# A change to a kernel

A Trainium2 kernel in raw Bass. Each change is traced through the code before it is run; then its result is given, and at the end why.

## The inputs

From the reference program:

~~~python
D_MODEL = 1024
BATCH = 1
SEQ = 256
DEPTH = 1
N_MIXERS = 4
HEAD_DIM = 64
N_Q_HEADS = D_MODEL // HEAD_DIM
N_KV_HEADS = 4
GQA_GROUP = N_Q_HEADS // N_KV_HEADS
ATTN_Q_DIM = N_Q_HEADS * HEAD_DIM
ATTN_KV_DIM = N_KV_HEADS * HEAD_DIM
ATTN_IN_DIM = ATTN_Q_DIM + 2 * ATTN_KV_DIM
SWA_WINDOW = 128
SWA_BLOCK = 128
MOBA_BLOCK = 256
MOBA_TOP_K = 3
MOBA_Q_CHUNK = 64
GLA_HEADS = 4
GLA_KEY_DIM = D_MODEL // (2 * GLA_HEADS)
GLA_VAL_DIM = D_MODEL // GLA_HEADS
GLA_GATE_RANK = 16
GLA_GATE_TEMP = 16.0
GLA_IN_DIM = 2 * GLA_HEADS * GLA_KEY_DIM + 2 * GLA_HEADS * GLA_VAL_DIM + GLA_GATE_RANK
HGRN_EXPAND = 128
HGRN_HEADS = D_MODEL // HGRN_EXPAND
HGRN_KEY_DIM = HGRN_EXPAND
HGRN_VAL_DIM = D_MODEL // HGRN_HEADS
HGRN_IN_DIM = 4 * D_MODEL
LIN_CHUNK = 64
D_FF = ((8 * D_MODEL + 3 * 256 - 1) // (3 * 256)) * 256
RMS_EPS = 1e-6
DEPTH_2 = 2
N_EVEN = (DEPTH_2 + 1) // 2
N_ODD = DEPTH_2 // 2
A_WIDTH = D_MODEL // 2
A_HEADS = 4
A_HEAD_DIM = A_WIDTH // A_HEADS
C_NOPE = 64
def setup_inputs(seed=0):
    out = dict(first_inputs(seed))
    for name, value in second_inputs(seed + 1).items():
        if name != "x":
            out[name + "_2"] = value
    return out
def setup_inputs(seed=0):
    import zlib
    import numpy as np
    out = dict(_drawn_inputs(seed))
    spreads = {}
    factors = {'norm_mix': 3.932,
     'norm_ffn': 3.049,
     'ab_norm_2': 3.131,
     'ab_head_g_2': 8.0,
     'ab_v_g_2': 6.694,
     'ab_bs_2': 6.406,
     'c_norm_2': 8.0,
     'c_q_g_2': 8.0,
     'c_kv_g_2': 8.0,
     'ffn_norm_2': 2.67,
     'final_norm_2': 2.84}
    for name, (base, spread) in spreads.items():
        noise = np.random.default_rng([zlib.crc32(name.encode()), seed]).standard_normal(out[name].shape)
        drawn = base * np.exp(spread * noise) if base else spread * noise
        out[name] = __import__('jax').numpy.asarray(drawn.astype(out[name].dtype))
    for name, factor in factors.items():
        out[name] = (out[name] * factor).astype(out[name].dtype)
    return out
~~~

## The kernel

This version passes the check below. Parts that the changes do not touch are left out, as marked.

~~~python
import math
from contextlib import ExitStack
import concourse.bass as bass
from concourse import mybir
F32 = mybir.dt.float32
F32R = mybir.dt.float32r
I32 = mybir.dt.int32
ALU = mybir.AluOpType
ACT = mybir.ActivationFunctionType
AX = mybir.AxisListType.X
P = 128
SEQ = 256
NT = SEQ // P
DM = 1024
KT = DM // P
EPS = 1e-6
# ... lines 17 to 30 left out
QL, KVL = 384, 256
# ... lines 32 to 37 left out
SLOTS = 4
SLOT = 2048
class Chunk:
    def __init__(self, index, slot, use, prev, shape):
        self.index, self.slot, self.use, self.prev, self.shape = index, slot, use, prev, shape
# ... lines 43 to 46 left out
    at = [0]
    sched = {}
    def add(phase, shape, slot=None):
# ... lines 50 to 73 left out
    at[0] = 0
# ... lines 75 to 99 left out
def build(nc, t_in, out):
    sched, n_chunks, plain_slot = weight_schedule()
    order = [c for phase in sched.values() for c in phase]
    ctx = ExitStack()
    with ctx:
# ... lines 105 to 107 left out
        w_hi = [sb(f"w_hi{s}", [P, SLOT], F32R) for s in range(SLOTS)]
        w_lo = [sb(f"w_lo{s}", [P, SLOT], F32R) for s in range(SLOTS)]
        def view(ring, ch):
            k, n = ch.shape
            return ring[ch.slot][:, 0:k * n].rearrange("p (k n) -> p k n", k=k)
        x_res = sb("x_res", [P, NT, DM])
        x_norm = sb("x_norm", [P, NT, DM])
        xT_hi = sb("xT_hi", [P, NT, KT, P], F32R)
        xT_lo = sb("xT_lo", [P, NT, KT, P], F32R)
        gain = sb("gain", [P, 2, DM])
        ff_hi = [sb(f"ff_hi{i}", [P, 2, SEQ], F32R) for i in range(2)]
        ff_lo = [sb(f"ff_lo{i}", [P, 2, SEQ], F32R) for i in range(2)]
# ... lines 120 to 129 left out
        ssq = sb("ssq", [P, NT, 2])
        mean_sq = sb("mean_sq", [P, NT])
        rstd = sb("rstd", [P, NT])
        var = sb("var", [P, NT])
        rsq = sb("rsq", [P, NT])
        minus_half = sb("minus_half", [P, 16])
# ... lines 136 to 160 left out
        squares = take(P, NT, DM)
# ... lines 162 to 211 left out
        both_gains = take(P, DM)
        used[0] = num_at
        ab_junk = take(P, NT, DM)
# ... lines 215 to 219 left out
        g4 = x_norm[0:AH, 0, :].rearrange("p (k t) -> p k t", k=4)
        g_am = x_norm[0:AH, 1, :].rearrange("p (k t) -> p k t", k=4)
        g_nM = x_norm[0:AH, 0, 0:2 * SEQ].rearrange("p (d t) -> p d t", d=2)
# ... lines 223 to 246 left out
        c_tmp = take(P, 2 * SEQ)
        c_csT = take(P, 2 * NT * P).rearrange("p (w t j a i) -> p w t j a i", w=2, t=NT, j=4, a=2)
        c_R = x_norm[:, 0, 0:512]
        c_of = x_norm[:, 0, 512:1024]
        c_rdx = x_norm[:, 1, 0:512].rearrange("p (t h e) -> p t h e", t=NT, h=4)
# ... lines 252 to 258 stand in the diff
            "act_chain dve_chain pool_chain ab_uh ab_ul ab_r2_ready ab_rc_ready ab_diag_ready ab_R_psum ab_scaled "
            "warm_ready gain_rows_loaded gain_cols_psum gain_cols_ready "
            "head1_loaded head2_loaded head_t head_xh head_xl swa_rb_ready swa_R_psum swap_ready "
            "ff1_sg ff1_h ff1_t ff1_hi ff1_lo ff2_t ff2_relu ff2_h ff2_hi ff2_lo "
            "swa_q_ready swa_k_ready swa_v_ready swa_scores swa_biased swa_nmax swa_probs swa_pt_psum "
            "swa_pt_ready swa_o_psum swa_o_ready swa_oT_psum swa_oh_ready swa_ol_ready "
# ... lines 265 to 272 left out
            "out_stored"
# ... lines 274 to 276 left out
        ffn_phases = ("ffn2a", "ffn2b")
# ... lines 278 to 280 left out
        phase_of_norm = {1: "swa_out", 2: "ffn1", 4: "ab_out", 5: "ffn2a", 6: "c_out", 7: "ffn2b"}
        additions = {n: i for i, n in enumerate(phase_of_norm)}
        LATENTS = ((0, 1), (0, 0), (1, 1), (1, 0))
        LAT_COLS = (slice(0, QL), slice(QL, QL + KVL))
        LAT_TILES = (slice(0, 3), slice(3, 5))
# ... lines 286 to 290 left out
        SWAP_BANK = (5, 2)
        norm_order = [(n, t) for n in range(8) for t in range(NT)]
        xn_order = [(n, t) for n in (0, 1, 3, 2, 4, 5, 6, 7) for t in range(NT)]
        turn = {nt: i + 1 for i, nt in enumerate(norm_order)}
        DEFERRED = (4, 6)
        UNSCALED = (2, 3, 4, 5, 6)
# ... lines 297 to 302 stand in the diff
            return 2 * xn_order.index((n, t)) + 1 + j - 2 * NT
        def quarter(first, second, t, q):
            i = 4 * t + q
            return S[(first, second)[i % 2]], i // 2 + 1
        def quarter_bank(q):
            return bank[q][:, 0:2 * P]
# ... lines 309 to 312 left out
        def mixed(ch, e, cols):
            return view(w_raw, ch).rearrange("p k (h e) -> p k h e", e=e)[:, :, :, cols]
# ... lines 315 to 321 left out
        def raw_values(ch):
            return mixed(ch, CN + CV, slice(CN, CN + CV))
        def raw_nope(ch):
            return mixed(ch, CN + CV if ch.shape[0] == 2 else CD, slice(0, CN))
        def raw_rope(ch):
            return mixed(ch, CD, slice(CN, CD))
# ... lines 328 to 338 left out
        def _(sp):
            sp.dma_start(x_res[:, 0], t_in["x"][0, 0:P]).then_inc(S["x0_loaded"], 16)
            def small_inputs():
                sp.dma_start(pos_i[:], t_in["positions_2"][0].rearrange("(t p) -> p t", p=P),
                              allow_slow_non_contiguous=True).then_inc(S["pos_loaded"], 16)
                sp.dma_start(sinks[:], t_in["swa_sinks"].broadcast_to([P, NQH])).then_inc(S["sinks_loaded"], 16)
                sp.dma_start(prows[0:40, :], t_in["ab_conv_2"][0].rearrange("j (f c) -> (j f) c", c=P)).then_inc(S["small_loaded"], 16)
                sp.dma_start(prows[40:44, :], t_in["ab_head_g_2"][0].rearrange("(f c) -> f c", c=P)).then_inc(S["small_loaded"], 16)
                sp.dma_start(prows[44:48, :], t_in["ab_v_g_2"][0].rearrange("(f c) -> f c", c=P)).then_inc(S["small_loaded"], 16)
                sp.dma_start(gate_b[:], t_in["ab_gate_b_2"][0].rearrange("(a b) -> a b", b=1),
                              allow_slow_non_contiguous=True).then_inc(S["small_loaded"], 16)
                sp.dma_start(ws[:], t_in["ab_ws_2"][0].rearrange("g t s -> t g s")).then_inc(S["ws_loaded"], 16)
                sp.dma_start(bs_all[:],
                              t_in["ab_bs_2"].broadcast_to([P, BG, P])).then_inc(S["ws_loaded"], 16)
            def load(ch, src, it=0, stride=0):
                if ch.prev is not None:
                    sp.wait_ge(S["lo_done"], ch.prev + 1 + it * stride)
                sp.dma_start(view(w_raw, ch), src).then_inc(loaded[ch.slot], 16)
# ... lines 357 to 363 left out
            for i, ch in zip((5, 4, 0, 1, 2, 3), sched["swa_in"]):
                if ch.index == 0:
                    for q, done in enumerate((S["head_loaded"], S["head1_loaded"], S["head2_loaded"], loaded[ch.slot])):
                        k = slice(2 * q, 2 * q + 2)
                        sp.dma_start(view(w_raw, ch)[:, k], cols(w, i * CW, CW)[:, k]).then_inc(done, 16)
                    sp.dma_start(x_res[:, 1], t_in["x"][0, P:SEQ]).then_inc(S["x1_loaded"], 16)
# ... lines 370 to 383 left out
            with sp.Fori(0, N1 - 3) as it:
# ... lines 385 to 400 left out
            def squared_relu(layer):
# ... lines 402 to 405 left out
                with sp.Fori(0, N2 // 2 - 1) as it:
# ... lines 407 to 414 left out
            for i, ch in enumerate(sched["c_in"]):
                at, half = ((QL, KVL + CR), (0, QL))[i // 2], slice(4 * (i % 2), 4 * (i % 2) + 4)
                load(ch, cols(w, *at)[:, half])
            for i, ch in enumerate(sched["c_ukv"]):
                load(ch, cols(t_in["c_w_ukv_2"][0], i * DM, DM))
            for i, ch in enumerate(sched["c_uq"]):
                load(ch, cols(t_in["c_w_uq_2"][0], i * 4 * CD, 4 * CD))
            w = by_rows(t_in["c_w_out_2"][0])
            for i, ch in enumerate(sched["c_out"]):
# ... lines 424 to 433 stand in the diff
        @block.gpsimd
        def _(pool):
            chain = [0]
            def step(ins):
                chain[0] += 1
                ins.then_inc(S["pool_chain"], 1)
                pool.wait_ge(S["pool_chain"], chain[0])
            def load_gain(n):
                src = norm_gain[n].rearrange("(a d) -> a d", a=1).broadcast_to([P, DM])
                pool.dma_start(gain[:, n % 2], src).then_inc(S["gain_loaded"], 16)
            def norm(*order):
                for n, t in order:
                    pool.wait_ge(S["ssq_ready"], half_turn(n, t, 1))
                    step(pool.tensor_scalar(mean_sq[:, t:t + 1], ssq[:, t, 0:1], ssq[:, t, 1:2], EPS, ALU.add, ALU.add))
                    pool.tensor_tensor(rstd[:, t:t + 1], mean_sq[:, t:t + 1], minus_half[:, 0:1],
                                       ALU.pow).then_inc(S["rstd_ready"], 1)
            pool.memset(minus_half[:], -0.5)
# ... lines 451 to 453 left out
            pool.wait_ge(S["x1_loaded"], 16)
# ... lines 455 to 462 left out
            norm((0, 0), (0, 1))
            pool.wait_ge(S["rstd_ready"], NT)
            pool.tensor_copy(swa_rb, rstd[:].unsqueeze(2).broadcast_to([P, NT, P])).then_inc(S["swa_rb_ready"], 1)
            def next_gain(n):
                pool.wait_ge(S["xn_ready"], xn_turn(n, 1, 1))
# ... lines 468 to 483 left out
            for t in range(NT):
                pool.wait_ge(S["ssq_ready"], half_turn(2, t, 1))
                step(pool.tensor_scalar(ab_var[:, t:t + 1], ssq[:, t, 0:1], ssq[:, t, 1:2], EPS, ALU.add, ALU.add))
                step(pool.tensor_scalar(ab_ev[:, t:t + 1], ab_var[:, t:t + 1], EPS, 0.0, ALU.mult, ALU.add))
                pool.tensor_tensor(ab_r2[:, t:t + 1], ab_var[:, t:t + 1], minus_half[:, 0:1], ALU.pow).then_inc(S["ab_r2_ready"], 1)
            for t in range(NT):
                pool.wait_ge(S["ssq_ready"], half_turn(3, t, 1))
                step(pool.tensor_scalar(ab_m[:, t:t + 1], ab_ssq[:, t, 0:1], ab_ssq[:, t, 1:2], 0.0, ALU.add, ALU.add))
                step(pool.tensor_scalar(ab_me[:, t:t + 1], ab_m[:, t:t + 1], ab_ev[:, t:t + 1], 0.0, ALU.add, ALU.add))
                pool.tensor_tensor(ab_rc[:, t:t + 1], ab_me[:, t:t + 1], minus_half[:, 0:1], ALU.pow).then_inc(S["ab_rc_ready"], 1)
            next_gain(2)
            next_gain(3)
            pool.wait_ge(S["mm_done"], sched["ab_in"][3].index + 1)
# ... lines 497 to 506 left out
            def group_rstd(sumsq, ready, count=1, at=slice(0, 8)):
                pool.wait_ge(S[sumsq], count)
                step(pool.tensor_scalar(ab_ms[:, at], ab_ss[:, at], 1.0 / P, EPS, ALU.mult, ALU.add))
                pool.tensor_tensor(ab_rs[:, at], ab_ms[:, at], minus_half[:, at], ALU.pow).then_inc(S[ready], 1)
# ... lines 511 to 516 left out
            for p in range(2):
                group_rstd("h_sumsq", "h_rstd", p + 1, slice(4 * p, 4 * p + 4))
# ... lines 519 to 522 left out
            for t in range(NT):
                pool.wait_ge(S["ssq_ready"], half_turn(5, t, 1))
                step(pool.tensor_scalar(c_var[:, t:t + 1], ssq[:, t, 0:1], ssq[:, t, 1:2], EPS, ALU.add, ALU.add))
                step(pool.tensor_scalar(c_ev[:, t:t + 1], c_var[:, t:t + 1], EPS, 0.0, ALU.mult, ALU.add))
                pool.tensor_tensor(c_r[:, t:t + 1], c_var[:, t:t + 1], minus_half[:, 0:1], ALU.pow).then_inc(S["c_var_ready"], 1)
            for i, (t, j) in enumerate(LATENTS):
                pool.wait_ge(S["c_ssq"], i + 1)
                step(pool.tensor_scalar(c_ms[:, t, j:j + 1], c_ss[:, t, j:j + 1], c_ev[:, t:t + 1], 0.0, ALU.add, ALU.add))
                pool.tensor_tensor(c_rs[:, t, j:j + 1], c_ms[:, t, j:j + 1], minus_half[:, 0:1], ALU.pow).then_inc(S["c_rstd"], 1)
            for n in range(QUADS):
                pool.wait_ge(S["c_rden_ready"], n + 1)
# ... lines 534 to 540 stand in the diff
            def step(ins):
                chain[0] += 1
                ins.then_inc(S["act_chain"], 1)
                act.wait_ge(S["act_chain"], chain[0])
            act.dma_start(gain_rows[:], t_in["norm_mix"][0].rearrange("(k c) -> k c", c=P)).then_inc(S["gain_rows_loaded"], 16)
            split = [0]
            def high(ch, it=0, stride=0):
                act.wait_ge(loaded[ch.slot], 16 * (ch.use + 1) + it * (16 if stride else 0))
                if ch.prev is not None:
                    act.wait_ge(S["mm_done"], ch.prev + 1 + it * stride)
                act.activation(view(w_hi, ch), view(w_raw, ch), ACT.Copy).then_inc(S["hi_done"], 1)
            def high_half(ch, half):
                if half == 0:
                    act.wait_ge(loaded[ch.slot], 16 * (ch.use + 1))
                    act.wait_ge(S["mm_done"], ch.prev + 1)
                ins = act.activation(view(w_hi, ch)[:, half], view(w_raw, ch)[:, half], ACT.Copy)
                if half:
                    ins.then_inc(S["hi_done"], 1)
# ... lines 559 to 562 left out
            def sum_squares(n, t, js=(0, 1)):
                for j in js:
                    if n == 0:
                        act.wait_ge(S[("x0_loaded", "x1_loaded")[t]], 16)
                    elif n == 3:
                        act.wait_ge(S["xn_ready"], xn_turn(2, t, j))
                        act.activation(squares[:, t, HALF_D[j]], x_res[:, t, HALF_D[j]], ACT.Square, scale=DM ** -0.5,
                                       accum_out=ab_ssq[:, t, j:j + 1]).then_inc(S["ssq_ready"], 1)
                        continue
                    else:
                        act.wait_ge(S["resid_ready"], 4 * additions[n] + 2 * t + j + 1)
                    if turn[n, t] > 1 and j == 0:
                        act.wait_ge(S["ssq_ready"], half_turn(n, t, 0) - 1)
                    aside = (ab_junk if n == 2 else squares if n in UNSCALED else x_norm)[:, t, HALF_D[j]]
                    act.activation(aside, x_res[:, t, HALF_D[j]], ACT.Square, scale=DM ** -0.5,
                                   accum_out=ssq[:, t, j:j + 1]).then_inc(S["ssq_ready"], 1)
            def transposed_high(n, t, halves=(0, 1)):
                for half in halves:
                    act.wait_ge(S["t_psum"], 4 * n + 2 * t + half + 1)
                    act.activation(xT_hi[:, t, 4 * half:4 * half + 4, :].rearrange("p k c -> p (k c)"),
                                   bank[2 * t + half][:], ACT.Copy).then_inc(S["xTh_ready"], 1)
# ... lines 584 to 597 left out
            def scaled_high(t, q):
                act.wait_ge(*quarter("head_t", "t_psum", t, q))
                for i in range(2):
                    k = 2 * q + i
                    last = act.activation(xT_hi[:, t, k, :], quarter_bank(q)[:, i * P:(i + 1) * P], ACT.Copy,
                                          scale=gain_cols[:, k:k + 1])
                last.then_inc(quarter("head_xh", "xTh_ready", t, q)[0], 1)
            def head_high(ch, at, ready, done):
                act.wait_ge(ready, 16)
                act.activation(view(w_hi, ch)[:, at], view(w_raw, ch)[:, at], ACT.Copy).then_inc(done, 1)
# ... lines 608 to 622 left out
            act.wait_ge(S["mm_done"], c[0].index + 1)
            act.wait_ge(S["rstd_ready"], NT)
# ... lines 625 to 628 left out
            def swa_probabilities(g):
                act.wait_ge(S["swa_nmax"], g + 1)
                for j in range(4):
                    h = 4 * g + j
                    for t, (a, b) in enumerate(SWA_PARTS):
                        s = swa_s[:, g % 2, j, a:b]
                        act.activation(s, s, ACT.Exp, bias=swa_nm[:, t, h:h + 1],
                                       accum_out=swa_sum[:, t, h:h + 1]).then_inc(S["swa_probs"], 1)
            def swa_transposed(g):
                for u in range(3):
                    act.wait_ge(S["swa_pt_psum"], 3 * g + u + 1)
                    act.activation(swa_pT[:, g % 2, 4 * u:4 * u + 4, :].rearrange("p a b -> p (a b)"),
                                   bank[SWA_PT_BANK[g][u]][:], ACT.Copy).then_inc(S["swa_pt_ready"], 1)
                    if u == 1 and g >= 1:
                        swa_operand(g - 1)
            def swa_operand(g):
                act.wait_ge(S["swa_oT_psum"], g + 1)
                act.activation(xT_hi[:, :, 2 * g:2 * g + 2, :], bank[3][:].rearrange("p (t k c) -> p t k c", t=NT, k=2),
                               ACT.Copy).then_inc(S["swa_oh_ready"], 1)
# ... lines 648 to 665 left out
            def silu_gate(ch, i, it=0):
                act.wait_ge(S["mm_done"], ch.index + 1 + 3 * it)
                act.activation(ff_act[:], bank[0][:].rearrange("p (a b) -> p a b", a=2),
                               ACT.Silu).then_inc(S["ff1_sg"], 1)
            def hidden_high(i, it=0, buf=0):
                act.wait_ge(S["ff1_h"], i + 1 + it)
                act.activation(ff_hi[buf][:], ff_h[:], ACT.Copy).then_inc(S["ff1_hi"], 1)
            def first_hidden_high(transposed, count, ready):
                act.wait_ge(S[transposed], count)
                act.activation(ff_hi[0][:], bank[2][:].rearrange("p (a b) -> p a b", a=2), ACT.Copy).then_inc(S[ready], 1)
# ... lines 676 to 700 left out
            def plain_high(t):
                for half in range(2):
                    act.wait_ge(S["t_psum"], 4 * 2 + 2 * t + half + 1)
                    act.activation(uT_hi[:, t, 4 * half:4 * half + 4, :].rearrange("p k c -> p (k c)"),
                                   bank[2 * t + half][:], ACT.Copy).then_inc(S["ab_uh"], 1)
            def scaled_high(t, half):
                act.wait_ge(S["ab_scaled"], 2 * t + half + 1)
                act.activation(xT_hi[:, t, 4 * half:4 * half + 4, :].rearrange("p k c -> p (k c)"),
                               bank[2 * t + half][:], ACT.Copy).then_inc(S["xTh_ready"], 1)
            def mixing_values(i):
                ch = c[i]
                act.wait_ge(S["mm_done"], ch.index + 1)
# ... lines 713 to 717 left out
            def spatial_values(i):
                ch = c[2 + i]
                act.wait_ge(S["mm_done"], ch.index + 1)
# ... lines 721 to 747 left out
            act.wait_ge(S["mm_done"], c[3].index + 1)
            high_upto(c[6].index + 1)
            act.wait_ge(S["small_loaded"], 64)
            act.wait_ge(S["mm_done"], c[4].index + 1)
# ... lines 752 to 764 left out
            for i in range(4):
                ch = c[5 + i]
                act.wait_ge(S["mm_done"], ch.index + 1)
                act.activation(ab_pad[:, 2 * i:2 * i + 2, 2:2 + SEQ], pairs(5 + i), ACT.Copy).then_inc(S["qk_padded"], 1)
# ... lines 769 to 773 left out
            def gating_u(i):
                ch = c[9 + i]
                act.wait_ge(S["mm_done"], ch.index + 1)
                act.activation(ab_u[:, 2 * i:2 * i + 2, :], pairs(9 + i), ACT.Gelu_apprx_tanh).then_inc(S["u_ready"], 1)
            def output_gate(i):
                ch = c[11 + i]
                act.wait_ge(S["mm_done"], ch.index + 1)
# ... lines 781 to 788 left out
            def numerators(h):
                for d in range(2):
                    act.wait_ge(S["num_psum"], 2 * h + d + 1)
                    act.activation(ab_num[:, d, h], bank[4 + d][:, 0:2 * (AD + 1)].rearrange("p (t v) -> p t v", t=NT),
                                   ACT.Copy).then_inc(S["num_ready"], 1)
            def full_high(j):
                act.wait_ge(S["ab_full"], j + 1)
                k = ab_slot[j]
                act.activation(xT_hi[:, :, k, :], ab_cv[:, j, :].rearrange("p (t c) -> p t c", t=NT),
                               ACT.Copy).then_inc(S["ab_hi"], 1)
# ... lines 799 to 801 left out
            act.activation(ab_em.rearrange("p d t h -> p t d h"), ab_t[:, :, 2:4, :], ACT.Exp, scale=-1.0).then_inc(S["g_em_ready"], 1)
# ... lines 803 to 827 left out
            def relu_square(f, ch, i, buf, it=0):
                act.wait_ge(S["mm_done"], ch.index + 1 + 4 * it)
                if not (f == 0 and i == 0):
                    act.wait_ge(S["ff2_lo"], N2 * f + i + 2 * it)
                act.activation(ff_act[:], bank[buf][:].rearrange("p (a b) -> p a b", a=2), ACT.Relu).then_inc(S["ff2_relu"], 1)
                act.wait_ge(S["ff2_relu"], N2 * f + i + 1 + 2 * it)
                act.activation(ff_hi[buf][:], ff_act[:], ACT.Square).then_inc(S["ff2_hi"], 1)
            def squared_relu(f, after):
                c = sched[ffn_phases[f]]
                act.wait_ge(S["mm_done"], c[0].index + 1)
# ... lines 838 to 870 left out
            def latent_squares(i):
# ... lines 872 to 874 left out
                else:
                    act.wait_ge(S["mm_done"], sched["c_in"][(3, 1)[j]].index + 1)
# ... lines 877 to 879 left out
                act.activation(x_norm[:, t, a], bank[4 + 2 * t + 1 - j][:, 0:a.stop - a.start], ACT.Square,
                               scale=(QL, KVL)[j] ** -0.5, accum_out=c_ss[:, t, j:j + 1]).then_inc(S["c_ssq"], 1)
            def latent_high(i):
                act.wait_ge(S["c_t_psum"], i + 1)
                t, k, src = latent_psum(i)
                act.activation(xT_hi[:, t, k, :], src, ACT.Copy).then_inc(S["c_xh"], 1)
            def high_values(ch):
                act.wait_ge(loaded[ch.slot], 16 * (ch.use + 1))
                act.wait_ge(S["mm_done"], ch.prev + 1)
                act.activation(headed(value_part(w_hi, ch), CV), raw_values(ch), ACT.Copy).then_inc(S["c_vh"], 1)
            def high_keys(ch):
                act.activation(headed(nope_part(w_hi, ch), CN), raw_nope(ch), ACT.Copy).then_inc(S["hi_done"], 1)
                split[0] += 1
            def high_queries(ch):
                act.wait_ge(loaded[ch.slot], 16 * (ch.use + 1))
                act.wait_ge(S["mm_done"], ch.prev + 1)
                act.activation(headed(nope_part(w_hi, ch), CN), raw_nope(ch), ACT.Copy)
                act.activation(headed(rope_part(w_hi, ch), CR), raw_rope(ch), ACT.Copy).then_inc(S["hi_done"], 1)
                split[0] += 1
            def values(count, i, t):
                act.wait_ge(S["c_v_psum"], count)
                act.activation(c_v[:, t, i * 512:(i + 1) * 512], bank[V_BANK[i][t]][:], ACT.Copy).then_inc(S["c_v_ready"], 1)
            def query_tiles(n):
                act.wait_ge(S["c_qn_psum"], n + 1)
                act.activation(c_qn[:, 2 * n:2 * n + 2, :].rearrange("p a b -> p (a b)"), bank[QN_BANK[n]][:],
                               ACT.Copy, scale=-SCALE).then_inc(S["c_qn_ready"], 1)
            def rope_raw(j):
                act.wait_ge(S["mm_done"], sched["c_uq"][2 * j + 1].index + 1)
                act.activation(c_raw[:, j], bank[QR_BANK[j]][:], ACT.Copy).then_inc(S["c_raw_ready"], 1)
# ... lines 909 to 921 left out
            act.activation(c_cs.rearrange("p a b -> p (a b)"), bank[1][:], ACT.Copy, scale=-SCALE).then_inc(S["c_cs_ready"], 1)
# ... lines 923 to 935 left out
            act.activation(c_kr, bank[4][:, 0:SEQ], ACT.Copy).then_inc(S["c_krT_ready"], 1)
# ... lines 937 to 940 left out
            def probabilities(p):
# ... lines 942 to 944 left out
                for e in range(2):
                    h = 2 * p + e
                    for t in range(NT):
                        at = slice(t * SEQ, (t + 1) * SEQ)
                        act.activation(c_p[:, p % 2, e, at], bank[score_bank(p, e)][:, at], ACT.Exp, scale=-1.0,
                                       bias=c_nm[:, p, e, t:t + 1], accum_out=c_sum[:, t, h:h + 1]).then_inc(S["c_probs"], 1)
            def denominators(n):
# ... lines 952 to 954 left out
                act.activation(c_R, bank[1][:], ACT.Copy).then_inc(S["c_R_ready"], 1)
            def output_high(n):
                act.wait_ge(S["c_of_ready"], n + 1)
                act.activation(xT_hi[:, :, 2 * n:2 * n + 2, :], features(c_of), ACT.Copy).then_inc(S["c_oh"], 1)
# ... lines 959 to 968 left out
            high_upto(o[2].index + 1)
            output_high(QUADS - 1)
            high_upto(o[3].index + 1)
            for ch in o[:2]:
                high_upto(ch.index + 1 + SLOTS)
            c = sched["ffn2b"]
# ... lines 975 to 981 stand in the diff
            def step(ins):
                chain[0] += 1
                ins.then_inc(S["dve_chain"], 1)
                dve.wait_ge(S["dve_chain"], chain[0])
            dve.memset(warm, 0.0).then_inc(S["warm_ready"], 1)
            split = [0]
            def low(ch, it=0, stride=0):
                dve.wait_ge(S["hi_done"], ch.index + 1 + it * stride)
                dve.tensor_tensor(view(w_lo, ch), view(w_raw, ch), view(w_hi, ch).bitcast(F32),
                                  ALU.subtract).then_inc(S["lo_done"], 1)
            def low_half(ch, half):
                if half == 0:
                    dve.wait_ge(S["hi_done"], ch.index + 1)
                ins = dve.tensor_tensor(view(w_lo, ch)[:, half], view(w_raw, ch)[:, half],
                                        view(w_hi, ch)[:, half].bitcast(F32), ALU.subtract)
                if half:
                    ins.then_inc(S["lo_done"], 1)
# ... lines 999 to 1002 left out
            def normalise(n, t, dst):
                dve.wait_ge(S["gain_loaded"], 16 * n)
                dve.wait_ge(S["rstd_ready"], rstd_turn[n, t])
                for d in HALF_D:
                    dve.scalar_tensor_tensor(out=dst[:, t, d], in0=x_res[:, t, d], scalar=rstd[:, t:t + 1],
                                             in1=gain[:, n % 2, d], op0=ALU.mult, op1=ALU.mult).then_inc(S["xn_ready"], 1)
            def transposed_low(n, t, halves=(0, 1)):
                for half in halves:
                    dve.wait_ge(S["xTh_ready"], 4 * n + 2 * t + half + 1)
                    k = slice(4 * half, 4 * half + 4)
# ... lines 1013 to 1015 left out
            def add_residual(n, t, js=(0, 1)):
                for j in js:
                    d = HALF_D[j]
                    if (t, j) == (1, 1):
                        dve.wait_ge(S["mm_done"], sched[phase_of_norm[n]][-1].index + 1)
                    else:
                        dve.wait_ge(S["acc_done"], 3 * additions[n] + 2 * t + j + 1)
                    if n == 4:
                        ins = dve.scalar_tensor_tensor(out=x_res[:, t, d], in0=x_res[:, t, d], scalar=ab_r2[:, t:t + 1],
                                                       in1=bank[4 + 2 * t + j][:], op0=ALU.mult, op1=ALU.add)
                    elif n - 1 in DEFERRED:
                        ins = dve.scalar_tensor_tensor(out=x_res[:, t, d], in0=bank[4 + 2 * t + j][:], scalar=rsq[:, t:t + 1],
                                                       in1=x_res[:, t, d], op0=ALU.mult, op1=ALU.add)
                    else:
                        ins = dve.tensor_tensor(x_res[:, t, d], x_res[:, t, d], bank[4 + 2 * t + j][:], ALU.add)
                    ins.then_inc(S["resid_ready"], 1)
# ... lines 1032 to 1042 left out
            def gained(n, t, j):
                d = HALF_D[j]
                dve.wait_ge(S["gain_loaded"], 16 * n)
                dve.wait_ge(S["resid_ready"], 4 * additions[n] + 2 * t + j + 1)
                dve.tensor_tensor(x_norm[:, t, d], x_res[:, t, d], gain[:, n % 2, d], ALU.mult).then_inc(S["xn_ready"], 1)
# ... lines 1048 to 1059 left out
            def squared_factor(n):
                for t in range(NT):
                    dve.wait_ge(S["ssq_ready"], half_turn(n, t, 1))
                    step(dve.tensor_scalar(var[:, t:t + 1], ssq[:, t, 0:1], ssq[:, t, 1:2], EPS, ALU.add, ALU.add))
                step(dve.reciprocal(rsq[:], var[:]))
            def rope_angles():
                dve.wait_ge(S["pos_loaded"], 16)
# ... lines 1067 to 1116 left out
            dve.wait_ge(S["mm_done"], c[1].index + 1)
# ... lines 1118 to 1125 left out
            def queries(i):
                dve.wait_ge(S["mm_done"], c[2 + i].index + 1)
# ... lines 1128 to 1139 left out
            dve.wait_ge(S["sinks_loaded"], 16)
# ... lines 1141 to 1196 left out
            def hidden(ch, i, it=0, buf=0):
                dve.wait_ge(S["ff1_sg"], i + 1 + it)
                dve.wait_ge(S["mm_done"], ch.index + 1 + 3 * it)
# ... lines 1200 to 1202 left out
                dve.tensor_tensor(ff_lo[buf][:], ff_h[:], ff_hi[buf][:].bitcast(F32), ALU.subtract).then_inc(S["ff1_lo"], 1)
            def first_hidden_low(high, count, ready):
                dve.wait_ge(S[high], count)
                dve.tensor_tensor(ff_lo[0][:], bank[2][:].rearrange("p (a b) -> p a b", a=2),
                                  ff_hi[0][:].bitcast(F32), ALU.subtract).then_inc(S[ready], 1)
            enter(1, 1, 0, c[3].index + 1)
            dve.wait_ge(S["ff1_sg"], 1)
            dve.wait_ge(S["mm_done"], c[1].index + 1)
# ... lines 1211 to 1233 left out
            def both_gained(t, j):
                d = HALF_D[j]
                dve.wait_ge(S["resid_ready"], 4 * additions[2] + 2 * t + j + 1)
                dve.tensor_tensor(x_norm[:, t, d], x_res[:, t, d], both_gains[:, d], ALU.mult).then_inc(S["xn_ready"], 1)
# ... lines 1238 to 1240 left out
                dve.tensor_tensor(x_res[:, t, d], x_res[:, t, d], gain[:, 0, d], ALU.mult).then_inc(S["xn_ready"], 1)
# ... lines 1242 to 1412 left out
            def hidden2(f, i, buf, it=0):
# ... lines 1414 to 1417 left out
                dve.tensor_tensor(ff_lo[buf][:], ff_h[:], ff_hi[buf][:].bitcast(F32), ALU.subtract).then_inc(S["ff2_lo"], 1)
# ... lines 1419 to 1470 left out
            def latent_low(i):
                dve.wait_ge(S["c_xh"], i + 1)
                t, k, src = latent_psum(i)
                dve.tensor_tensor(xT_lo[:, t, k, :], src, xT_hi[:, t, k, :].bitcast(F32), ALU.subtract).then_inc(S["c_xl"], 1)
# ... lines 1475 to 1491 left out
            def low_keys(i):
                ch = sched["c_ukv"][i]
                dve.wait_ge(S["hi_done"], ch.index + 1)
                dve.tensor_tensor(headed(nope_part(w_lo, ch), CN), raw_nope(ch), headed(nope_part(w_hi, ch), CN).bitcast(F32),
                                  ALU.subtract).then_inc(S["lo_done"], 1)
                split[0] += 1
            def low_queries(ch):
                dve.wait_ge(S["hi_done"], ch.index + 1)
                dve.tensor_tensor(headed(nope_part(w_lo, ch), CN), raw_nope(ch), headed(nope_part(w_hi, ch), CN).bitcast(F32),
                                  ALU.subtract)
                dve.tensor_tensor(headed(rope_part(w_lo, ch), CR), raw_rope(ch), headed(rope_part(w_hi, ch), CR).bitcast(F32),
                                  ALU.subtract).then_inc(S["lo_done"], 1)
                split[0] += 1
            def key_tiles(i, m):
                if m == 0:
                    dve.wait_ge(S["c_k_psum"], i + 1)
                else:
                    dve.wait_ge(S["mm_done"], sched["c_ukv"][i].index + 1)
# ... lines 1510 to 1557 left out
            def reciprocals(n):
                dve.wait_ge(S["c_probs"], 8 * (n + 1))
                hs = slice(4 * n, 4 * n + 4)
# ... lines 1561 to 1572 left out
            def output_low(n):
                dve.wait_ge(S["c_oh"], n + 1)
                k = slice(2 * n, 2 * n + 2)
# ... lines 1576 to 1593 left out
            output(QUADS - 1)
            low_upto(o[2].index + 1)
            output_low(QUADS - 1)
            c = sched["c_out"]
            low_upto(c[3].index + 1)
            low_upto(c[0].index + 1 + SLOTS)
# ... lines 1600 to 1608 stand in the diff
                pe.matmul(out, sh, mh, start=first, stop=False)
                pe.matmul(out, sh, ml, start=False, stop=False)
                return pe.matmul(out, sl, mh, start=False, stop=last)
            def arrived(ch, it=0, stride=0):
                pe.wait_ge(S["lo_done"], ch.index + 1 + it * stride)
            def feature_major(ch, dst, between=None):
                hi, lo = view(w_hi, ch), view(w_lo, ch)
                n = ch.shape[1]
                for f in range(max(1, n // P)):
                    w = min(n, P)
                    o = dst[0:w, f * SEQ:(f + 1) * SEQ].rearrange("p (t c) -> p t c", t=NT)
                    if f == 1 and between:
                        between()
                    for k in range(KT):
                        if ch.index == 1 and f == 0 and k == KT // 2:
                            arrived(ch)
                        last = product(o, hi[:, k, f * w:(f + 1) * w], lo[:, k, f * w:(f + 1) * w],
                                       xT_hi[:, :, k, :], xT_lo[:, :, k, :], k == 0, k == KT - 1)
                last.then_inc(S["mm_done"], 1)
            def token_major(ch, dst, kts=KT, k0=0, ts=(0, 1), tile0=None, low_count=None, at=()):
                hi, lo = view(w_hi, ch), view(w_lo, ch)
                for t in ts:
                    for k in range(kts):
# ... lines 1632 to 1636 left out
                        last = product(dst[t], xT_hi[:, t, k0 + k, :], xT_lo[:, t, k0 + k, :], hi[:, k, :], lo[:, k, :],
# ... lines 1638 to 1640 left out
                    if t == NT - 1:
                        last.then_inc(S["mm_done"], 1)
            def accumulate(ch, stat_hi, stat_lo, first=False, end=False, ts=(0, 1), phase_end=False, norm=None,
                           before=()):
                hi, lo = view(w_hi, ch), view(w_lo, ch)
                for t in ts:
                    for j in range(2):
# ... lines 1648 to 1655 left out
                        if phase_end and (t, j) != (1, 1):
                            last.then_inc(S["acc_done"], 1)
                    if t == NT - 1:
                        last.then_inc(S["mm_done"], 1)
# ... lines 1660 to 1662 left out
            def transpose_tile(t, n=None, halves=(0, 1)):
                for half in halves:
                    if n is not None:
                        pe.wait_ge(S["xn_ready"], xn_turn(n, t, half))
# ... lines 1667 to 1715 left out
            def head_transposes(t):
                pe.wait_ge(S[("x0_loaded", "x1_loaded")[t]], 16)
# ... lines 1718 to 1724 left out
            def head_values(t, q):
                pe.wait_ge(*quarter("head_xl", "xTl_ready", t, q))
                if t == 0:
                    if q < 3:
                        pe.wait_ge(S["head_lo"], q + 1)
                    else:
                        arrived(c[0])
                hi, lo = view(w_hi, c[0]), view(w_lo, c[0])
# ... lines 1733 to 1743 left out
            last.then_inc(S["mm_done"], 1)
            pe.wait_ge(S["head_lo"], 4)
# ... lines 1746 to 1760 left out
            pe.wait_ge(S["small_loaded"], 64)
            pe.transpose(bank[0][:, 0:48], prows, ident[0:48, 0:48]).then_inc(S["params_psum"], 1)
            pe.wait_ge(S["ws_loaded"], 32)
# ... lines 1764 to 1779 left out
            def swa_transposes(g, u):
# ... lines 1781 to 1785 left out
                for b in range(4):
                    j, part = (4 * u + b) // 3, (4 * u + b) % 3
# ... lines 1788 to 1872 left out
            def plain_visit(i, t, low_count=None, at=()):
                if t == 0:
                    arrived(c[i])
                hi, lo = view(w_hi, c[i]), view(w_lo, c[i])
# ... lines 1877 to 1884 left out
                if t == NT - 1:
                    last.then_inc(S["mm_done"], 1)
# ... lines 1887 to 1986 left out
            operand_out(o[0], AB_OUT_ORDER[0], first=True)
# ... lines 1988 to 1990 left out
            for t in range(NT):
# ... lines 1992 to 1996 left out
                operand_out(o[3], AB_OUT_ORDER[3], ts=(t,), end=True, phase_end=True, norm=4)
            def up2(ch, buf, it=0):
                arrived(ch, it, 4)
                feature_major(ch, bank[buf])
            def down2(f, ch, i, buf, it=0, **more):
                arrived(ch, it, 4)
                pe.wait_ge(S["ff2_lo"], N2 * f + i + 1 + 2 * it)
                accumulate(ch, lambda t, k: ff_hi[buf][:, k, t * P:(t + 1) * P],
                           lambda t, k: ff_lo[buf][:, k, t * P:(t + 1) * P], **more)
            def squared_relu(f, use, n):
# ... lines 2007 to 2009 left out
                down2(f, c[2], 0, 0, first=True)
                up2(c[3], 0)
                down2(f, c[4], 1, 1)
                up2(c[5], 1)
                with pe.Fori(0, N2 // 2 - 2) as it:
                    down2(f, c[6], 2, 0, it)
# ... lines 2016 to 2024 stand in the diff
                def visit(t, low_count=None, at=()):
                    for i in range(2):
                        ch = c[2 * part + i]
                        if t == 0:
                            arrived(ch)
                        if low_count:
                            pe.wait_ge(S["xTl_ready"], low_count + i)
                        hi, lo = view(w_hi, ch), view(w_lo, ch)
                        o = bank[4 + 2 * t + part][:, 0:ch.shape[1]]
                        for k in range(4):
# ... lines 2035 to 2037 left out
                            last = product(o, xT_hi[:, t, 4 * i + k, :], xT_lo[:, t, 4 * i + k, :], hi[:, k, :], lo[:, k, :],
                                           i == 0 and k == 0, i == 1 and k == 3)
                        if t == NT - 1:
                            last.then_inc(S["mm_done"], 1)
# ... lines 2042 to 2044 left out
            def latent_transposes(i):
                pe.wait_ge(S["c_cn_ready"], i + 1)
                t, k, dst = latent_psum(i)
                for kk in range(k.start, k.stop):
                    last = pe.transpose(dst[:, kk - k.start, :], x_norm[:, t, kk * P:(kk + 1) * P], ident[:])
# ... lines 2050 to 2057 left out
            def values(i, t):
# ... lines 2059 to 2061 left out
                hi, lo = value_part(w_hi, ch), value_part(w_lo, ch)
# ... lines 2063 to 2072 left out
            def keys(i):
                ch = sched["c_ukv"][i]
                arrived(ch)
                hi, lo = nope_part(w_hi, ch), nope_part(w_lo, ch)
                for m in range(2):
                    for j in range(2):
                        last = feature_tile(bank[K_BANK[i][m]][:, j * SEQ:(j + 1) * SEQ], hi, lo, LAT_TILES[1], 2 * m + j)
                    last.then_inc(S["c_k_psum" if m == 0 else "mm_done"], 1)
            def queries(n):
                ch = sched["c_uq"][n]
                arrived(ch)
                hi, lo = nope_part(w_hi, ch), nope_part(w_lo, ch)
# ... lines 2085 to 2089 left out
                last.then_inc(S["mm_done"], 1)
# ... lines 2091 to 2189 left out
            for p in range(PAIRS):
# ... lines 2191 to 2193 left out
                elif p == PAIRS - 2:
                    pe.wait_ge(S["c_ol"], 1)
                    operand_out(o[0], 0, first=True, ts=(0,))
                else:
                    operand_out(o[0], 0, first=True, ts=(1,))
                if p % 2:
                    denominators(p // 2)
                outputs(p)
            for t in range(NT):
                operand_out(o[1], 1, ts=(t,))
            pe.wait_ge(S["c_ol"], 4)
            for t in range(NT):
# ... lines 2206 to 2211 stand in the diff
          "c_w_uq_2", "c_w_ukv_2", "c_w_out_2", "ffn_norm_2", "ffn_w1_2", "ffn_w2_2", "final_norm_2")
def kernel(**inputs):
    import numpy as np
    import concourse.bacc as bacc
    from concourse.bass_utils import run_bass_kernel_spmd
    nc = bacc.Bacc("TRN2", target_bir_lowering=False, num_devices=1)
# ... lines 2218 to 2222 left out
    out = nc.dram_tensor("out_0", (1, SEQ, DM), F32, kind="ExternalOutput").ap()
# ... lines 2224 to 2226 left out
~~~

## The check

Each version is built for the chip and then run in the instruction-level simulator with its race detector on. The run must end, and the outputs must be finite and agree with the reference within bounds. A version can fail by a data race, a semaphore race, a deadlock, NaN or inf, wrong values, a read of memory that it has not written, or a refusal by the build. The simulator fills memory that was never written with NaN and refuses most reads of bytes that still belong to an earlier tile.

## Change 1, to the kernel above

~~~diff
--- before.py
+++ after.py
@@ -252,7 +252,7 @@
         psum = ctx.enter_context(nc.psum_tensor("bank", [P, 8, 512], F32))
         bank = [psum[:, i] for i in range(8)]
         S = {n: ctx.enter_context(nc.semaphore(n)) for n in (
-            "hi_done lo_done mm_done acc_done head_loaded head_hi head_lo x0_loaded x1_loaded sinks_loaded small_loaded ws_loaded pos_loaded "
+            "hi_done lo_done mm_done acc_done mean_ready head_loaded head_hi head_lo x0_loaded x1_loaded sinks_loaded small_loaded ws_loaded pos_loaded "
             "gain_loaded cgain_loaded consts_ready dist_step "
             "resid_ready ssq_ready rstd_ready xn_ready t_psum xTh_ready xTl_ready "
             "params_psum params_ready wsT_psum wsT_ready rope_angle rope_ready "
@@ -297,6 +297,7 @@
         rstd_turn = {nt: i + 1 for i, nt in enumerate(nt for nt in norm_order if nt[0] not in UNSCALED)}
         SWA_PT_BANK = ((2, 2, 2), (2, 2, 2), (2, 2, 2), (2, 0, 1))
         HALF_D = (slice(0, DM // 2), slice(DM // 2, DM))
+        LAST_D = (slice(0, DM // 2), slice(DM // 2, 3 * DM // 4), slice(3 * DM // 4, DM))
         def half_turn(n, t, j):
             return 2 * turn[n, t] - 1 + j
         def xn_turn(n, t, j):
@@ -424,10 +425,9 @@
                 load(ch, w[:, i])
             squared_relu(1)
             o = out[0].rearrange("(t p) d -> p t d", p=P)
-            for t in range(NT):
-                for j in range(2):
-                    sp.wait_ge(S["xn_ready"], xn_turn(7, t, j))
-                    sp.dma_start(o[:, t, HALF_D[j]], x_norm[:, t, HALF_D[j]]).then_inc(S["out_stored"], 16)
+            for t, j in ((0, 0), (0, 1), (1, 1)):
+                sp.wait_ge(S["xn_ready"], xn_turn(7, t, j))
+                sp.dma_start(o[:, t, HALF_D[j]], x_norm[:, t, HALF_D[j]]).then_inc(S["out_stored"], 16)
             sp.wait_ge(S["out_stored"], 32 * NT)
         norm_gain = [t_in["norm_mix"][0], t_in["norm_ffn"][0], t_in["final_norm"], t_in["ab_norm_2"][0],
                      t_in["ffn_norm_2"][0], t_in["c_norm_2"][0], t_in["ffn_norm_2"][1], t_in["final_norm_2"]]
@@ -534,7 +534,9 @@
                 if n:
                     pool.wait_ge(S["c_R_psum"], n)
                 pool.tensor_copy(c_rdx, c_rden[:, :, 4 * n:4 * n + 4].unsqueeze(3).broadcast_to([P, NT, 4, CV])).then_inc(S["c_rdx_ready"], 1)
-            norm((7, 0), (7, 1))
+            for t in range(NT):
+                pool.wait_ge(S["mean_ready"], t + 1)
+                pool.tensor_tensor(rstd[:, t:t + 1], mean_sq[:, t:t + 1], minus_half[:, 0:1], ALU.pow).then_inc(S["rstd_ready"], 1)
         @block.scalar
         def _(act):
             chain = [0]
@@ -975,7 +977,15 @@
             enter_deferred(5, 6, c[2].index + 1)
             squared_relu(1, 0)
             sum_squares(7, 0)
-            sum_squares(7, 1)
+            for i, d in enumerate(LAST_D):
+                act.wait_ge(S["resid_ready"], 4 * additions[7] + 3 + i)
+                act.activation(squares[:, 1, d], x_res[:, 1, d], ACT.Square, scale=DM ** -0.5,
+                               accum_out=(ssq[:, 1, 0:1], ssq[:, 1, 1:2], var[:, 1:2])[i]).then_inc(S["ssq_ready"], 1)
+            d = HALF_D[0]
+            act.wait_ge(S["xn_ready"], xn_turn(7, 1, 0))
+            act.wait_ge(S["rstd_ready"], rstd_turn[7, 1])
+            step(act.activation(x_norm[:, 1, d], x_norm[:, 1, d], ACT.Copy, scale=rstd[:, 1:2]))
+            act.dma_start(out[0].rearrange("(t p) d -> p t d", p=P)[:, 1, d], x_norm[:, 1, d]).then_inc(S["out_stored"], 16)
         @block.vector
         def _(dve):
             chain = [0]
@@ -1600,9 +1610,30 @@
             low_upto(c[1].index + 1 + SLOTS)
             enter_deferred(5, 6, sched["ffn2b"][2].index + 1)
             squared_relu(1, 0)
-            for t in range(NT):
-                add_residual(7, t)
-                normalise(7, t, x_norm)
+            def closing_add(src, d):
+                dve.scalar_tensor_tensor(out=x_res[:, 1, d], in0=src, scalar=rsq[:, 1:2], in1=x_res[:, 1, d],
+                                         op0=ALU.mult, op1=ALU.add).then_inc(S["resid_ready"], 1)
+            add_residual(7, 0)
+            dve.wait_ge(S["ssq_ready"], half_turn(7, 0, 1))
+            dve.tensor_scalar(mean_sq[:, 0:1], ssq[:, 0, 0:1], ssq[:, 0, 1:2], EPS, ALU.add, ALU.add).then_inc(S["mean_ready"], 1)
+            normalise(7, 0, x_norm)
+            dve.wait_ge(S["acc_done"], 3 * additions[7] + 3)
+            closing_add(bank[6][:], HALF_D[0])
+            gained(7, 1, 0)
+            dve.wait_ge(S["acc_done"], 3 * additions[7] + 4)
+            closing_add(bank[7][:], HALF_D[1])
+            dve.wait_ge(S["mm_done"], sched["ffn2b"][-1].index + 1)
+            dve.wait_ge(S["resid_ready"], 4 * additions[7] + 4)
+            closing_add(bank[2][:, 0:256], LAST_D[2])
+            dve.wait_ge(S["resid_ready"], 4 * additions[7] + 5)
+            step(dve.tensor_tensor(x_norm[:, 1, HALF_D[1]], x_res[:, 1, HALF_D[1]], gain[:, 1, HALF_D[1]], ALU.mult))
+            dve.wait_ge(S["ssq_ready"], half_turn(7, 1, 1))
+            step(dve.tensor_scalar(var[:, 0:1], ssq[:, 1, 0:1], ssq[:, 1, 1:2], EPS, ALU.add, ALU.add))
+            dve.wait_ge(S["ssq_ready"], half_turn(7, 1, 1) + 1)
+            dve.tensor_scalar(mean_sq[:, 1:2], var[:, 1:2], var[:, 0:1], None, ALU.add).then_inc(S["mean_ready"], 1)
+            dve.wait_ge(S["rstd_ready"], rstd_turn[7, 1])
+            dve.tensor_scalar(x_norm[:, 1, HALF_D[1]], x_norm[:, 1, HALF_D[1]], rstd[:, 1:2], None,
+                              ALU.mult).then_inc(S["xn_ready"], 1)
         @block.tensor
         def _(pe):
             def product(out, sh, sl, mh, ml, first, last):
@@ -2016,9 +2047,22 @@
                     up2(c[7], 0, it)
                     down2(f, c[8], 3, 1, it)
                     up2(c[9], 1, it)
-                for t in range(NT):
+                for t in ((0, 1), (0,))[f]:
                     down2(f, c[-2], N2 - 2, 0, ts=(t,))
                     down2(f, c[-1], N2 - 1, 1, ts=(t,), end=True, phase_end=True, norm=(5, None)[f])
+            def closing_tile():
+                c = sched["ffn2b"]
+                def part(ch, buf, dst, d, first=False, end=False):
+                    hi, lo = view(w_hi, ch), view(w_lo, ch)
+                    for k in range(2):
+                        last = product(dst, ff_hi[buf][:, k, P:2 * P], ff_lo[buf][:, k, P:2 * P], hi[:, k, d], lo[:, k, d],
+                                       first and k == 0, end and k == 1)
+                    return last
+                part(c[-2], 0, bank[6][:], HALF_D[0])
+                part(c[-1], 1, bank[6][:], HALF_D[0], end=True).then_inc(S["acc_done"], 1)
+                part(c[-2], 0, bank[7][:], HALF_D[1]).then_inc(S["mm_done"], 1)
+                part(c[-1], 1, bank[7][:, 0:256], LAST_D[1], end=True).then_inc(S["acc_done"], 1)
+                part(c[-1], 1, bank[2][:, 0:256], LAST_D[2], first=True, end=True).then_inc(S["mm_done"], 1)
             squared_relu(0, 3, 4)
             c = sched["c_in"]
             def entry(part):
@@ -2206,6 +2250,7 @@
                 operand_out(o[2], 2, ts=(t,))
                 operand_out(o[3], 3, ts=(t,), end=True, phase_end=True, norm=6)
             squared_relu(1, 5, 6)
+            closing_tile()
 INPUTS = ("x", "norm_mix", "norm_ffn", "swa_w_in", "swa_sinks", "swa_w_out", "ffn_w_gate_up", "ffn_w_down",
           "final_norm", "positions_2", "ab_norm_2", "ab_w_in_2", "ab_conv_2", "ab_gate_b_2", "ab_head_g_2",
           "ab_v_g_2", "ab_ws_2", "ab_bs_2", "ab_w_out_2", "c_norm_2", "c_w_in_2", "c_q_g_2", "c_kv_g_2",
~~~

### Trace

1. Hunks in order.
   - The semaphore `mean_ready` and the tuple `LAST_D` (columns 0:512, 512:768, 768:1024) are added.
   - SP stores three output pieces instead of four.
   - Pool drops `norm((7, 0), (7, 1))` and computes only the power, from `mean_sq` to `rstd`.
   - ACT sums the squares of tile 1 in three pieces into `ssq[:, 1, 0:1]`, `ssq[:, 1, 1:2]` and `var[:, 1:2]`, then scales and stores the first half of tile 1.
   - DVE gets a hand-written closing with `closing_add`.
   - PE restricts the final `down2` pair for f=1 to t=0 and adds `closing_tile` over banks 6, 7 and 2.

2. Base counts. `additions[7]` is 5, so `resid_ready` starts this norm at 20 and `acc_done` at 15. `turn` is 15 for (7,0) and 16 for (7,1), so `half_turn` gives 29, 30, 31, 32. `rstd_turn` covers n = 0, 1, 7 and gives 5 and 6. `xn_turn` gives 25, 26 for tile 0 and 27, 28 for tile 1.

3. Do PE counts still add up? With f=1 and `ts=(0,)`, `accumulate` increments `acc_done` for (0,0) and (0,1), giving 16 and 17. Its `mm_done` line is guarded by `t == NT - 1`, so neither chunk counts there. `closing_tile` then gives `acc_done` 18 after bank 6, `mm_done` for c[-2] after bank 7 with c[-2], `acc_done` 19 after bank 7 columns 0:256, and `mm_done` for c[-1] after bank 2. The `mm_done` total is unchanged, and the final value equals `sched["ffn2b"][-1].index + 1`. For f=0 the tuple still gives (0, 1).

4. Are the sums complete? Banks 6 and 7 hold tile 1's earlier contributions from `down2` calls with both tiles. `part` uses `ff_hi[buf][:, k, P:2 * P]`, which is tile 1 of `down2`'s lambda.
   - Bank 6 gets c[-2] and c[-1] over 0:512.
   - Bank 7 gets c[-2] over 512:1024, then c[-1] over 512:768 into columns 0:256.
   - The missing c[-1] part for 768:1024 goes to bank 2 with `first=True`.

   DVE adds all of bank 7, then bank 2 onto `LAST_D[2]`, each times `rsq[:, 1:2]`. Linear scaling makes the two additions equal the old single one. Widths are 512, 512, 256 and 256, each within a bank.

5. Does the start flag in bank 2 destroy anything? The clear covers only bank 2's bits. The latest visible reads before it are those of the norm-6 transposes (`bank[2 * t + half]`) and of the first hidden unit (`first_hidden_high`, `first_hidden_low`). `down2` waits for `ff2_lo` before the first accumulation, and the operands exist only after the high and low splits read their PSUM. The entry lines are left out, but these dependencies put those reads before the closing tile. Nothing printed leaves a bank 2 reader open.

6. Could PE and DVE meet in a bank? DVE reads bank 6 after `acc_done` 18 while PE writes 7. DVE reads bank 7 after 19, when PE has only bank 2 left. Matmuls start and complete in program order, as the Trainium skill's TensorE page says, so count 19 also covers the c[-2] write to columns 256:512. Those columns carry no stop flag of their own; the PSUM page says that hardware allows a synchronised mid-group read and that `last_mm` has no observable effect on hardware. Bank 2 is read after `mm_done`. No overlap remains.

7. DVE read-after-write on `x_res`. `add_residual(7, 0)` waits 16 and 17 and gives `resid_ready` 21, 22. The bank 6 add gives 23, and `gained(7, 1, 0)` waits exactly 20 + 2 + 0 + 1 = 23. The bank 7 add gives 24; the bank 2 add waits 24 and gives 25; the gain product waits 25. ACT reads columns 512:768 after 24 while DVE rewrites 768:1024 only, so the two touch different bytes. The third ACT piece waits 25.

8. Does the dropped ACT wait on `ssq_ready` at 30 matter? ACT's first piece waits `resid_ready` 23, and DVE waited `half_turn(7, 0, 1)` = 30 before its closing adds. The order is inherited through DVE. ACT increments give 31, 32, 33 for the three pieces.

9. Statistics. DVE writes `var[:, 0:1]` after 32 from both `ssq` columns plus EPS, with `step` completing it. It then waits 33 for ACT's `var[:, 1:2]` and adds it, so EPS enters once. The earlier reader of `var`, `step(dve.reciprocal(rsq[:], var[:]))`, completes before DVE issues the increment that releases ACT. `mean_sq` was formerly Pool's, read in norm 1; Pool's later `c_rdx_ready` work separates it from this use. The `None` second scalar gives a single-operation instruction, and a [P, 1] pointer scalar is legal on DVE.

10. `rstd`: Pool waits `mean_ready` 1 then 2 and raises `rstd_ready` to 5 then 6. `normalise(7, 0, x_norm)` waits 5; its `mean_ready` increment is issued before that wait, so no cycle arises. For tile 1, DVE raises `mean_ready` to 2 before waiting 6. ACT has issued all three sums before it waits for `xn_ready` and `rstd_ready`. Every wait points to work already issued ahead of any blocking wait.

11. `x_norm` bytes. ACT's squares for (7,0) go into `x_norm[:, 0]`, finished by 30 before DVE overwrites them. Tile 1's squares now go to `squares[:, 1]`, which matters because `gained` may write `x_norm[:, 1, 0:512]` at the same time. Norm 6 already used `squares` and nothing printed reads it afterwards; its overlap with feed-forward buffers depends on left-out allocations. The first half is written by DVE (27), then ACT waits 27 and 6, scales in place, waits on its chain and starts the DMA. The second half's product is completed by `step`, scaled after `rstd_ready` 6, and counted 28; SP waits 28 for (1, 1).

12. Stores. SP posts 3 × 16 and ACT 16, which makes 64 = `32 * NT`. The only wait is for the full total, so mixed sources cannot satisfy it early. All four quarters of `out` are written once. Gain 7 sits in `gain[:, 1]`, guarded by `gain_loaded` at 112 in both `normalise` and `gained`; the later direct use of `gain[:, 1, HALF_D[1]]` follows those waits.

13. One more semaphore is allocated against the 256 on the core, of which some are reserved. The full name list is left out, so the total cannot be formed; growth is one.

14. Weighing: no printed line gives a fault. The riskiest new access is DVE's read of the whole of bank 7 with columns 256:512 still lacking c[-1]; it is closed by `acc_done` 19 together with the separate add from `bank[2][:, 0:256]`. Remaining doubt lies in the left-out arena and entry lines. The forecast is that the version should pass.

Verdict before the run: it passes the check (chance of passing: 88 in 100).

### Result

The version passed the check. It also gave the right result on a Trainium2 chip.

## Why change 1 passed

A near version was refused by the build:

~~~text
ValueError: I-516: Engine Pool is invalid for TensorScalarPtr instruction. Must be DVE. A scalar_tensor_tensor runs only on the Vector engine (DVE), and the compiler refuses the program. Use nc.vector.scalar_tensor_tensor
  line 2274, in kernel: build(nc, t_in, out)
  line 434, in build: @block.gpsimd
  line 543, in _: closing_factor(0, mean_sq[:, 0:1], ssq[:, 0, 1:2])
  line 538, in closing_factor: pool.scalar_tensor_tensor(out=rstd[:, t:t + 1], in0=latest, scalar=so_far, in1=minus_half[:, 0:1], op0=ALU.add,
~~~

From that version to this one (the hunks that bear on the fault; one other is left out):

~~~diff
--- before.py
+++ after.py
@@ -253,5 +253,5 @@
         bank = [psum[:, i] for i in range(8)]
         S = {n: ctx.enter_context(nc.semaphore(n)) for n in (
-            "hi_done lo_done mm_done acc_done head_loaded head_hi head_lo x0_loaded x1_loaded sinks_loaded small_loaded ws_loaded pos_loaded "
+            "hi_done lo_done mm_done acc_done mean_ready head_loaded head_hi head_lo x0_loaded x1_loaded sinks_loaded small_loaded ws_loaded pos_loaded "
             "gain_loaded cgain_loaded consts_ready dist_step "
             "resid_ready ssq_ready rstd_ready xn_ready t_psum xTh_ready xTl_ready "
@@ -535,15 +535,7 @@
                     pool.wait_ge(S["c_R_psum"], n)
                 pool.tensor_copy(c_rdx, c_rden[:, :, 4 * n:4 * n + 4].unsqueeze(3).broadcast_to([P, NT, 4, CV])).then_inc(S["c_rdx_ready"], 1)
-            def closing_factor(t, so_far, latest):
-                pool.scalar_tensor_tensor(out=rstd[:, t:t + 1], in0=latest, scalar=so_far, in1=minus_half[:, 0:1], op0=ALU.add,
-                                          op1=ALU.pow).then_inc(S["rstd_ready"], 1)
-            pool.wait_ge(S["ssq_ready"], half_turn(7, 0, 0))
-            step(pool.tensor_scalar(mean_sq[:, 0:1], ssq[:, 0, 0:1], EPS, 0.0, ALU.add, ALU.add))
-            pool.wait_ge(S["ssq_ready"], half_turn(7, 0, 1))
-            closing_factor(0, mean_sq[:, 0:1], ssq[:, 0, 1:2])
-            pool.wait_ge(S["ssq_ready"], half_turn(7, 1, 1))
-            step(pool.tensor_scalar(mean_sq[:, 1:2], ssq[:, 1, 0:1], ssq[:, 1, 1:2], EPS, ALU.add, ALU.add))
-            pool.wait_ge(S["ssq_ready"], half_turn(7, 1, 1) + 1)
-            closing_factor(1, mean_sq[:, 1:2], var[:, 1:2])
+            for t in range(NT):
+                pool.wait_ge(S["mean_ready"], t + 1)
+                pool.tensor_tensor(rstd[:, t:t + 1], mean_sq[:, t:t + 1], minus_half[:, 0:1], ALU.pow).then_inc(S["rstd_ready"], 1)
         @block.scalar
         def _(act):
@@ -1619,21 +1611,25 @@
             enter_deferred(5, 6, sched["ffn2b"][2].index + 1)
             squared_relu(1, 0)
-            def closing_add(i):
-                if i < 2:
-                    dve.wait_ge(S["acc_done"], 3 * additions[7] + 3 + i)
-                else:
-                    dve.wait_ge(S["mm_done"], sched["ffn2b"][-1].index + 1)
-                d = LAST_D[i]
-                at = slice(d.start % 512, d.start % 512 + d.stop - d.start)
-                dve.scalar_tensor_tensor(out=x_res[:, 1, d], in0=bank[6 + d.start // 512][:, at], scalar=rsq[:, 1:2],
-                                         in1=x_res[:, 1, d], op0=ALU.mult, op1=ALU.add).then_inc(S["resid_ready"], 1)
+            def closing_add(src, d):
+                dve.scalar_tensor_tensor(out=x_res[:, 1, d], in0=src, scalar=rsq[:, 1:2], in1=x_res[:, 1, d],
+                                         op0=ALU.mult, op1=ALU.add).then_inc(S["resid_ready"], 1)
             add_residual(7, 0)
+            dve.wait_ge(S["ssq_ready"], half_turn(7, 0, 1))
+            dve.tensor_scalar(mean_sq[:, 0:1], ssq[:, 0, 0:1], ssq[:, 0, 1:2], EPS, ALU.add, ALU.add).then_inc(S["mean_ready"], 1)
             normalise(7, 0, x_norm)
-            closing_add(0)
+            dve.wait_ge(S["acc_done"], 3 * additions[7] + 3)
+            closing_add(bank[6][:], HALF_D[0])
             gained(7, 1, 0)
-            closing_add(1)
-            closing_add(2)
+            dve.wait_ge(S["acc_done"], 3 * additions[7] + 4)
+            closing_add(bank[7][:], HALF_D[1])
+            dve.wait_ge(S["mm_done"], sched["ffn2b"][-1].index + 1)
+            dve.wait_ge(S["resid_ready"], 4 * additions[7] + 4)
+            closing_add(bank[2][:, 0:256], LAST_D[2])
             dve.wait_ge(S["resid_ready"], 4 * additions[7] + 5)
             step(dve.tensor_tensor(x_norm[:, 1, HALF_D[1]], x_res[:, 1, HALF_D[1]], gain[:, 1, HALF_D[1]], ALU.mult))
+            dve.wait_ge(S["ssq_ready"], half_turn(7, 1, 1))
+            step(dve.tensor_scalar(var[:, 0:1], ssq[:, 1, 0:1], ssq[:, 1, 1:2], EPS, ALU.add, ALU.add))
+            dve.wait_ge(S["ssq_ready"], half_turn(7, 1, 1) + 1)
+            dve.tensor_scalar(mean_sq[:, 1:2], var[:, 1:2], var[:, 0:1], None, ALU.add).then_inc(S["mean_ready"], 1)
             dve.wait_ge(S["rstd_ready"], rstd_turn[7, 1])
             dve.tensor_scalar(x_norm[:, 1, HALF_D[1]], x_norm[:, 1, HALF_D[1]], rstd[:, 1:2], None,
~~~

The place most easily broken is the final rstd, which needs an addition and then a power. In the passing version DVE does the addition: `dve.tensor_scalar(mean_sq[:, 0:1], ssq[:, 0, 0:1], ssq[:, 0, 1:2], EPS, ALU.add, ALU.add)` for tile 0, and `dve.tensor_scalar(mean_sq[:, 1:2], var[:, 1:2], var[:, 0:1], None, ALU.add)` for tile 1. Pool waits on `mean_ready` and issues only `pool.tensor_tensor(..., ALU.pow)`, the form the earlier kernel already used.

The near version fused both on Pool: `pool.scalar_tensor_tensor(out=rstd[:, t:t + 1], in0=latest, scalar=so_far, ...)`. Its message gives the deciding rule: "A scalar_tensor_tensor runs only on the Vector engine (DVE)". The refusal stopped the build, so its other differences, such as the last quarter accumulating in bank 7 instead of bank 2, were not run.

The remaining order holds by counts. Pool raises `rstd_ready` to 5 and 6, after `mean_ready` 1 and 2. DVE forms tile 1's mean only after `ssq_ready` 32 and then 33. The bank 7 read follows `acc_done` 19, when PE has only the bank 2 product left. The four stores total 64, which is `32 * NT`.

The trace in hindsight. The forecast was right. Steps 9 and 10 decided the statistics path: sums on DVE, power alone on Pool, counts 5 and 6 correct. They checked the DVE operands, but never asked whether Pool's remaining instruction is legal there, which is what the near version got wrong; step 14 named the bank 7 read as riskiest instead. Step 9's separation of the old `mean_sq` read by Pool's later `c_rdx_ready` work is thin, since the printed lines do not give the DVE-side order. Steps 5 and 11 rested on left-out entry lines and allocations, step 13 on the left-out semaphore list; the pass shows that none of these fails in the simulator, and the chip gave the right result.

To carry over. When arithmetic is moved or fused between Pool and DVE, check each instruction form against its engine: per the message, a `scalar_tensor_tensor` is refused on Pool, so split it into an add and a power; here the add went to DVE, which hands the result over with a semaphore.
